# A change to a kernel

A Trainium2 kernel in raw Bass. Each change is traced through the code before it is run; then its result is given, and at the end why.

## The inputs

From the reference program:

~~~python
D_MODEL = 1024
BATCH = 1
SEQ = 512
DEPTH = 1
D_CONV = D_MODEL
CONV_WIDTH = 3
HEAD_DIM = 64
N_HEADS = D_MODEL // HEAD_DIM
N_KV_HEADS = N_HEADS // 8
GROUP = N_HEADS // N_KV_HEADS
WINDOW = 128
BLOCK = 128
N_BUCKETS = 32
MAX_DISTANCE = 128
D_FF = 4 * D_MODEL
EPS = 1e-6
NEG_INF = -1e30
Q_COLS = N_HEADS * HEAD_DIM
KV_COLS = N_KV_HEADS * HEAD_DIM
IN_COLS = 3 * D_CONV + Q_COLS + 2 * KV_COLS + 2 * D_MODEL
SPLITS = (D_CONV, 2 * D_CONV, 3 * D_CONV,
          3 * D_CONV + Q_COLS,
          3 * D_CONV + Q_COLS + KV_COLS,
          3 * D_CONV + Q_COLS + 2 * KV_COLS,
          3 * D_CONV + Q_COLS + 2 * KV_COLS + D_MODEL)
kernel_name = "hybrid_conv_swa_gated_block"
_drawn_inputs = setup_inputs
def setup_inputs(seed: int = 0) -> dict:
    key = jax.random.key(seed)
    ks = jax.random.split(key, 14)
    f32 = jnp.float32
    nrm = lambda k, shape, scale: jax.random.normal(k, shape, f32) * scale
    return {
        "x": nrm(ks[0], (BATCH, SEQ, D_MODEL), 1.0),
        "attn_norm_g": 1.0 + nrm(ks[1], (DEPTH, D_MODEL), 0.05),
        "w_in": nrm(ks[2], (DEPTH, D_MODEL, IN_COLS), D_MODEL ** -0.5),
        "conv_w": nrm(ks[3], (DEPTH, CONV_WIDTH, D_CONV), CONV_WIDTH ** -0.5),
        "w_conv_out": nrm(ks[4], (DEPTH, D_CONV, D_MODEL), D_CONV ** -0.5),
        "attn_sinks": nrm(ks[5], (DEPTH, N_HEADS), 0.5),
        "rel_bias": nrm(ks[6], (N_BUCKETS, N_HEADS), 0.5),
        "w_attn_out": nrm(ks[7], (DEPTH, Q_COLS, D_MODEL), Q_COLS ** -0.5),
        "w_o": nrm(ks[8], (DEPTH, D_MODEL, D_MODEL), D_MODEL ** -0.5),
        "mlp_norm_g": 1.0 + nrm(ks[9], (DEPTH, D_MODEL), 0.05),
        "w_up": nrm(ks[10], (DEPTH, D_MODEL, D_FF), D_MODEL ** -0.5),
        "w_down": nrm(ks[11], (DEPTH, D_FF, D_MODEL), D_FF ** -0.5),
        "final_norm_g": 1.0 + nrm(ks[12], (D_MODEL,), 0.05),
    }
def setup_inputs(seed=0):
    import zlib
    import numpy as np
    out = dict(_drawn_inputs(seed))
    spreads = {}
    factors = {'attn_sinks': 8.0}
    for name, (base, spread) in spreads.items():
        noise = np.random.default_rng([zlib.crc32(name.encode()), seed]).standard_normal(out[name].shape)
        drawn = base * np.exp(spread * noise) if base else spread * noise
        out[name] = __import__('jax').numpy.asarray(drawn.astype(out[name].dtype))
    for name, factor in factors.items():
        out[name] = (out[name] * factor).astype(out[name].dtype)
    return out
~~~

## The kernel

This version passes the check below. Parts that the changes do not touch are left out, as marked.

~~~python
from contextlib import ExitStack
import numpy as np
import concourse.bass as bass
from concourse import mybir
F32 = mybir.dt.float32
F32R = mybir.dt.float32r
ALU = mybir.AluOpType
ACT = mybir.ActivationFunctionType
P = 128
D = 1024
T = 512
KT = D // P
TB = T // P
HEADS, KV, HD = 16, 2, 64
# ... lines 15 to 18 left out
SCALE = HD ** -0.5
COL_B, COL_C, COL_X, COL_Q = 0, D, 2 * D, 3 * D
COL_KV = 4 * D
# ... lines 22 to 34 stand in the diff
    ratio = np.log(np.maximum(n, exact).astype(np.float32) / exact) / np.log(MAX_DIST / exact)
# ... lines 36 to 56 stand in the diff
    return s > WO and s % 2 == 1
# ... lines 58 to 74 left out
    before = [m for m in range(n) if slots[m] == slots[n]]
# ... lines 76 to 97 left out
def frees(engine, half, t):
    return sum(FREES[KINDS[x]][half] == engine for x in range(t + 1))
class Pass:
    def __init__(self, reg, first, end):
        self.reg, self.first, self.end = reg, first, end
def at(f, x, step, it):
    if isinstance(it, int):
        return f(x + step * it)
    v = [f(x + step * i) for i in range(it.first, it.end)]
    slope = v[1] - v[0]
    assert all(b - a == slope for a, b in zip(v, v[1:]))
    return it.reg * slope + (v[0] - slope * it.first)
def keys_of(n):
    return ((1,), P) if isinstance(n, int) and n == 0 else ((0, 1), 0)
def index(it):
    return it if isinstance(it, int) else it.reg
def first_of(it):
    return it if isinstance(it, int) else it.first
def build(nc, x, attn_norm_g, w_in, conv_w, w_conv_out, attn_sinks, rel_bias, w_attn_out, w_o,
          mlp_norm_g, w_up, w_down, final_norm_g, out):
    ctx = ExitStack()
    with ctx:
        base = -(-nc.sbuf_base // 64) * 64
        top = [base]
        def place(name, shape, dt=F32, offset=None):
            size = 4 * int(np.prod(shape[1:]))
            if offset is None:
                offset = top[0]
                top[0] = -(-(offset + size) // 64) * 64
            return nc.alloc_sbuf_tensor_at(name, shape, dt, offset=offset)
        ring_at = top[0]
        raw = [place(f"raw{i}", [P, 1024]) for i in range(4)]
        wgt = [place(f"wgt{i}", [P, 2, 2048], F32R) for i in range(3)]
# ... lines 131 to 134 left out
        qa = place("qa", [P, KT, T])
        y = place("y", [P, KT, T])
        one_at = top[0]
        bias = place("bias", [P, HEADS, 2 * P])
        qs = place("qs", [P, KT, 2, P], F32R)
        khi = place("khi", [P, KV, T], F32R)
        vnat = place("vnat", [P, TB, KV * HD])
        xn = place("xn", [P, TB, D], offset=one_at)
# ... lines 143 to 146 left out
        two_at = top[0]
        klo = place("klo", [P, KV, T], F32R)
# ... lines 149 to 161 left out
        ty_at = top[0]
        ty = place("ty", [P, 2, T])
        rbc = place("rbc", [P, TB, P], offset=ty_at + 4 * T)
        zc11, zc12, zc22 = (place(n, [P, 4, 2 * P], offset=o) for n, o in
# ... lines 166 to 172 stand in the diff
        home_at = [ring[7], ring[3], ring[1], ring[6], one[2], one[3], ring[4],
                   ring[1], qa_at + BUF, qa_at, ring[2], ring[7], ring[6], two[3], qa_at + 2 * BUF]
        high_at = [ring[5], ring[0]]
# ... lines 176 to 181 left out
        h2_sum = [place(f"h2_sum{i}", [P, 4, 2 * P], offset=o + BUF // 2) for i, o in enumerate(h2_at)]
        h2_a11, h2_a12, h2_a21, h2_a22 = (place(n, [P, 4, 2 * P], offset=o) for n, o in (
            ("h2_a11", h2_at[M5]), ("h2_a12", h2_at[M3]), ("h2_a21", h2_at[M7]), ("h2_a22", h2_at[N4] + BUF // 2)))
        hs_at = [qa_at + 2 * BUF, qa_at + 3 * BUF, two[3], two_at + 4 * KV * T + 4 * 8 * 2 * P]
        hs_hi = [place(f"hs_hi{i}", [P, 4, 2 * P], F32R, offset=o) for i, o in enumerate(hs_at)]
# ... lines 187 to 192 stand in the diff
        rbt = place("rbt", [HEADS, BUCKETS])
# ... lines 194 to 201 left out
        rms = place("rms", [P, 2, TB])
# ... lines 203 to 212 left out
        g1, g2 = 0, KT
        bias_rows = nc.dram_tensor("bias_rows", (HEADS, 3 * P), F32)
        h_sums = nc.dram_tensor("h_sums", (4, 2, P, 8 * P), F32)
        pair = [ctx.enter_context(nc.psum_tensor(f"pair{i}", [P, 2, T], F32)) for i in range(4)]
        bank = [pair[i // 2][:, i % 2, :] for i in range(8)]
        def region(s, i):
# ... lines 219 to 225 stand in the diff
        raw_in = [sem(f"raw_in{i}") for i in range(4)]
# ... lines 227 to 229 left out
        hi_ready, lo_ready = sem("hi_ready"), sem("lo_ready")
        half_ready = [sem(f"half_ready{j}") for j in range(2)]
        free_act = [sem(f"free_act{j}") for j in range(2)]
        free_dve = [sem(f"free_dve{j}") for j in range(2)]
        ident_step, zeroed, ext_step = sem("ident_step"), sem("zeroed"), sem("ext_step")
# ... lines 235 to 241 stand in the diff
                                                    ("qk_ready", "logits", "shift_ready", "exp_ready"))
# ... lines 243 to 248 left out
        hs_step, hs_split, hs_ready, hs_out = (sem(n) for n in ("hs_step", "hs_split", "hs_ready", "hs_out"))
# ... lines 250 to 276 left out
        def f32(ap):
            return ap.bitcast(F32)
        def cols(start, size):
            return bass.ds(start, size)
# ... lines 281 to 284 left out
        def weights(s, kh, nh):
            if s <= WO:
                w, row, col = (w_in, w_in, w_conv_out, w_attn_out, w_o)[s], 0, (COL_GC, COL_GA, 0, 0, 0)[s]
                kh = 1 - kh if s == WO else kh
            elif is_up(s):
                w, row, col = w_up, 0, D * ((s - WO) // 2)
            else:
                w, row, col = w_down, KT * ((s - WO) // 2 - 1), 0
            return w.rearrange("(k p) n -> p k n", p=P)[:, cols(row + 4 * kh, 4), col + 512 * nh:col + 512 * nh + 512]
# ... lines 294 to 299 stand in the diff
            return t[:, 4 * j:4 * j + 4, 2 * P * i:2 * P * i + 2 * P]
# ... lines 301 to 331 left out
        def four(r):
            return pair[r][:, :, :].rearrange("p a (b n) -> p (a b) n", b=2)
# ... lines 334 to 340 left out
        def _(sp):
            def load_chunk(c, step, it, src):
# ... lines 343 to 346 left out
                if backs[0] is not None:
                    wait_apart(sp, lo_ready, at(lambda v: v - min(backs) + 1, c, step, it))
                dst = raw[n][:, :].rearrange("p (k n) -> p k n", k=src.shape[1])
                sp.dma_start(dst, src).then_inc(raw_in[n], 16)
            def load_t(s, step, it, w, col):
# ... lines 352 to 375 stand in the diff
                sp.dma_start(home_rows(home_of(s, name)), weights(s, kh, nh)).then_inc(done, 16)
# ... lines 377 to 442 left out
        def _(pool):
            g = nc.gpsimd
            g.memset(ident[:, :], 0.0).then_inc(ident_step, 1)
# ... lines 446 to 449 left out
            pool.wait_ge(x_in[TB - 1], 16)
# ... lines 451 to 457 stand in the diff
            for b in range(BUCKETS):
                dist = np.flatnonzero(bucket == b)
                m0, n = 2 * P - 1 - int(dist[-1]), len(dist)
# ... lines 461 to 471 stand in the diff
                    g.affine_select(out=pt[:, part, 0, :], in_=pt[:, part, 1, :], compare_op=ALU.is_ge, fill=0.0, base=-P,
                                    pattern=[[0, 4], [1, P]], channel_multiplier=1).then_inc(pt_masked, 1)
            def add_t3(s):
                pool.wait_ge(b12_in, 16 * s) if s else pool.wait_ge(t3_base, 16)
                if s == GA:
                    pool.wait_ge(hs_in[HS.index(M7)], 32)
                pool.dma_start(home_rows(home_of(s, "T3")), weights(s, 1, 1), accum_op=ALU.add).then_inc(t3_in, 16)
# ... lines 479 to 514 left out
        def _(pe):
            mm = nc.tensor.matmul
            def transposed_strip(s, step, it, t, tstep, rhs, hooks={}):
                first = first_of(it)
                w = wgt[weight_slot(s + step * first)][:, :, :].rearrange("p c (k n) -> p c k n", k=KT)
                quarters = [(j, e) for j in range(2) for e in range(2)]
                for q, (j, e) in enumerate(quarters):
                    if e == 0 and t + tstep * first > 0:
                        who = FREES[KINDS[t - 1 + tstep * first]][j]
                        wait(pe, (free_act if who == "A" else free_dve)[j],
                             at(lambda v: frees(who, j, v), t - 1, tstep, it))
                    if j == 0:
                        wait(pe, lo_ready, at(lambda v: 2 * v + e + 1, s, step, it))
                    for k in range(4 * e, 4 * e + 4):
                        half = cols(j * P, P)
                        wh, wl = w[:, 0, k, half], w[:, 1, k, half]
                        mm(bank[j][:, :], wh, rhs[:, 0, k, :], start=(k == 0), stop=False)
                        mm(bank[j][:, :], wh, rhs[:, 1, k, :], start=False, stop=False)
                        last = mm(bank[j][:, :], wl, rhs[:, 0, k, :], start=False, stop=(k == KT - 1))
                    if e == 1:
                        last.then_inc(half_ready[j], 1)
                    for f in hooks.get(q, ()):
                        f()
# ... lines 538 to 559 left out
            def values(n, qd):
# ... lines 561 to 564 left out
                kg = qd // 2
                steps = [(kb, part) for kb in reversed(keys_of(n)[0]) for part in range(2)]
                for e, (kb, part) in enumerate(steps):
                    if e == 2:
                        wait(pe, pt_masked, 8 * n + (2 * qd - 6))
# ... lines 570 to 638 stand in the diff
# ... lines 639 to 643 left out
            def residual_transposes(i, j, r):
                for k in range(4):
                    for b in range(2):
                        last = nc.tensor.transpose(four(r)[:, k, b * P:(b + 1) * P],
# ... lines 648 to 824 left out
        def _(act):
# ... lines 826 to 831 left out
            def hi_chunks(s, step=0, it=0, chunks=(0, 1)):
                s1 = s + step * first_of(it)
                for e in chunks:
                    c, c1 = 2 * s + e, 2 * s1 + e
                    wait(act, raw_in[raw_slot(c1)], at(lambda v: 16 * raw_uses(v), c, 2 * step, it))
                    if e == 0:
                        slot_free(s - 2, step, it)
                    a(wgt[weight_slot(s1)][:, 0, 1024 * e:1024 * e + 1024], raw[raw_slot(c1)][:, :],
                      ACT.Copy).then_inc(hi_ready, 1)
            act.dma_start(prow[0:KT, :], attn_norm_g.rearrange("a (k p) -> (a k) p", p=P)).then_inc(rows_in, 16)
            act.dma_start(prow[KT:2 * KT, :], mlp_norm_g.rearrange("a (k p) -> (a k) p", p=P)).then_inc(rows_in, 16)
# ... lines 843 to 885 stand in the diff
                act.wait_ge(free_act[0], frees("A", 0, S_MIX - 1))
                for par in range(2):
                    half = slice(HD * par, HD * par + HD)
                    a(qs[half, :, par, ::-1], qa[half, :, cols(n * P, P)], ACT.Copy).then_inc(qs_hi, 1)
            def stage_values(n):
# ... lines 891 to 893 left out
                for kb in keys_of(n)[0]:
                    last = a(vs[:, kb, :, 0, :], block_values(n, kb), ACT.Copy)
# ... lines 896 to 909 left out
            def high_part(s, i):
# ... lines 911 to 918 left out
                elif n == 1:
                    act.wait_ge(lo_ready, 2 * S_OUT)
                else:
                    wait_used(act, *divmod(n - 2, 7))
                a(high[n % 2][:, :], home_raw[home_of(s, name)][:, :], ACT.Copy).then_inc(m_hi, 1)
            def mixer_block(n, it, before):
# ... lines 925 to 927 left out
                hi_chunks(S_MIX + 1, 3, it)
# ... lines 929 to 935 stand in the diff
                hi_chunks(S_MIX + 2, 3, it)
# ... lines 937 to 1232 left out
            act.dma_start(out[rows_of(3), 512:D], res[:, 3, 512:D]).then_inc(out_done, 16)
        @block.vector
        def _(dve):
            v = nc.vector
            def lo_chunks(s, step=0, it=0, chunks=(0, 1)):
                s1 = s + step * first_of(it)
                for e in chunks:
                    wait(dve, hi_ready, at(lambda w: 2 * w + e + 1, s, step, it))
# ... lines 1241 to 1328 stand in the diff
                    wait(dve, qs_hi, 2 * n + (par + 1))
                    v.tensor_tensor(qs[other, :, par, ::-1], qa[half, :, cols(n * P, P)], f32(qs[half, :, par, ::-1]),
                                    ALU.subtract).then_inc(qs_ready, 1)
# ... lines 1332 to 1365 left out
            def probs_lo(n, qd):
                wait(dve, pt_hi, 4 * n + (qd + 1))
                v.tensor_tensor(pt[:, 1, 1, :], bank[B_PT][:, :], f32(pt[:, 0, 1, :]), ALU.subtract).then_inc(pt_ready, 1)
            def attention_out(n, qd):
                wait_apart(dve, low_out, 4 * n + (qd + 1))
                for par in range(2):
                    hi, lo = (t[0:HD, 256 * par:256 * par + 256].rearrange("p (a n) -> p a n", a=2)[:, :, ::-1]
                              for t in (bank[B_PV], pv_low))
# ... lines 1374 to 1383 stand in the diff
                for i in (1, 0):
                    dve.wait_ge(conv1, n * 6 + (3 * j + 2 - i))
# ... lines 1386 to 1392 stand in the diff
            def sum_t2(s):
# ... lines 1394 to 1825 left out
~~~

## The check

Each version is built for the chip and then run in the instruction-level simulator with its race detector on. The run must end, and the outputs must be finite and agree with the reference within bounds. A version can fail by a data race, a semaphore race, a deadlock, NaN or inf, wrong values, a read of memory that it has not written, or a refusal by the build. The simulator fills memory that was never written with NaN and refuses most reads of bytes that still belong to an earlier tile.

## Change 1, to the kernel above

~~~diff
--- before.py
+++ after.py
@@ -22,13 +22,15 @@
 COL_GC = COL_KV + 2 * KV * HD
 COL_GA = COL_GC + D
 SC = 256
-S_KV, S_Q = 0, 1
-S_MIX = S_Q + 4
+S_KV = 0
+S_MIX = 1
 S_OUT = S_MIX + 3 * 4
 STAGES = 13
 GC, GA, CO, AO, WO = range(5)
 M1, N2, M6, M5, M7, M3, N4 = range(7)
 MOVING = ("B11", "B21", "T2", "T1", "T3", "B22", "T4")
+H_SUMS = {M6: 0, M5: 1, M7: 2, M3: 3}
+LATE_TILES = (0, 1, 4, 5, 2, 3, 6, 7)
 def t5_bucket(dist):
     n = np.maximum(dist, 0)
     exact = BUCKETS // 2
@@ -36,21 +38,19 @@
     large = np.minimum(exact + (ratio * (BUCKETS - exact)).astype(np.int32), BUCKETS - 1)
     return np.where(n < exact, n, large)
 def weight_slot(s):
-    if s < S_MIX:
-        return 0 if s == S_KV else (1, 2)[(s - S_Q) % 2]
+    if s == S_KV:
+        return 0
     return (1, 0, 2)[(s - S_MIX) % 3]
 def raw_slot(c):
-    if c < 2 * S_Q:
+    if c < 2 * S_MIX:
         return 2 + c
-    if c < 2 * S_MIX:
-        return (c - 2 * S_Q) % 4
     return (c - 2 * S_MIX) % 3
 def raw_uses(c):
     return sum(raw_slot(x) == raw_slot(c) for x in range(c + 1))
 def raw_back(c):
     return next((d for d in range(1, c + 1) if raw_slot(c - d) == raw_slot(c)), None)
-KINDS = (["kv"] + ["q"] * 4 + ["c", "x", "b"] * 4)
-FREES = {"kv": "AD", "q": "AD", "c": "AA", "x": "DD", "b": "DD"}
+KINDS = (["kv"] + ["c", "x", "b"] * 4)
+FREES = {"kv": "AD", "c": "AA", "x": "DD", "b": "DD"}
 def unit(s, i):
     return 7 * s + i
 def is_up(s):
@@ -166,7 +166,6 @@
                             (("zc11", ta_at), ("zc12", tz_at), ("zc22", ty_at)))
         m2_sum, m1_sum = (place(n, [P, 4, 2 * P], offset=o) for n, o in (("m2_sum", ta_at), ("m1_sum", tz_at)))
         gfin = place("gfin", [P, D], offset=ty_at)
-        diag = place("diag", [P, P], offset=ty_at)
         BUF = 4 * 2048
         ring = [ring_at + BUF * i for i in range(8)]
         one, two = ([o + BUF * i for i in range(4)] for o in (one_at, two_at))
@@ -187,6 +186,12 @@
         hs_lo = [place(f"hs_lo{i}", [P, 4, 2 * P], F32R, offset=o + BUF // 2) for i, o in enumerate(hs_at)]
         hs_sum = [place(f"hs_sum{i}", [P, 4, 2 * P], offset=o + BUF // 2) for i, o in enumerate(hs_at)]
         hs_part = place("hs_part", [P, 4, 2 * P], offset=hs_at[0])
+        pr_at = two_at + 4 * KV * T
+        q_at = {M1: ring[4], N2: ring[5], M6: pr_at, M5: one_at + BUF, M7: one[2], M3: ring[1], N4: pr_at}
+        ql_at = {**q_at, M1: ring[0], N2: one_at, M6: ring[0]}
+        q_raw = {i: place(f"q_raw{i}", [P, 2048], offset=o) for i, o in q_at.items()}
+        q_lo = {i: place(f"q_lo{i}", [P, 2048], F32R, offset=o) for i, o in ql_at.items()}
+        q_hi = [place(f"q_hi{i}", [P, 2048], F32R, offset=ring[6 + i]) for i in range(2)]
         g_hi, g_lo = (place(n, [P, 4, 2 * P], F32R, offset=one[3] + o) for n, o in (("g_hi", 0), ("g_lo", BUF // 2)))
         ident = place("ident", [P, P])
         pcol = place("pcol", [P, 5 * KT])
@@ -219,7 +224,9 @@
             chain, n2 = ((0, 1), (3, 0), (1, 3), (0, 1))[s] if s < WO else (0, 1) if is_up(s) else (1, 3)
             other = 3 if s == WO else 2
             return {N2: 2 if s == WO else n2, M5: other, M3: other}.get(i, chain)
-        B_SC, B_PT, B_PV, B_VT = 2, 4, 6, 7
+        B_SC, B_PT, B_PV, B_VT = 2, 4, 6, 3
+        B_KV, B_TILE = 2, 2
+        Q_REGION = {N2: 0, M5: 2, M3: 2}
         def sem(name):
             return ctx.enter_context(nc.semaphore(name))
         x_in = [sem(f"x_in{b}") for b in range(TB)]
@@ -235,7 +242,13 @@
         par_t, par_ready = sem("par_t"), sem("par_ready")
         sq_done, rms_step, xn_ready, xt_ready = sem("sq_done"), sem("rms_step"), sem("xn_ready"), sem("xt_ready")
         h_hi, h_ready = sem("h_hi"), sem("h_ready")
-        first_hi, first_lo = sem("first_hi"), sem("first_lo")
+        wide = sem("wide")
+        q_b11, q_b21, q_b22 = sem("q_b11"), sem("q_b21"), sem("q_b22")
+        q_t1_base, q_t1_in, q_t3_base, q_t3_in, q_t4_in, q_t2 = (
+            sem(n) for n in ("q_t1_base", "q_t1_in", "q_t3_base", "q_t3_in", "q_t4_in", "q_t2"))
+        q_high, q_low, q_prod = sem("q_high"), sem("q_low"), sem("q_prod")
+        q_c11, q_c12, q_c22, q_c21 = (sem(n) for n in ("q_c11", "q_c12", "q_c22", "q_c21"))
+        q_c11_base, q_c12_base, q_c22_base = (sem(n) for n in ("q_c11_base", "q_c12_base", "q_c22_base"))
         k_hi, vt_done, v_ready, conv1 = sem("k_hi"), sem("vt_done"), sem("v_ready"), sem("conv1")
         qs_hi, qs_ready, vs_hi, vs_ready = sem("qs_hi"), sem("qs_ready"), sem("vs_hi"), sem("vs_ready")
         qk_ready, logits, shift_ready, exp_ready = (sem(n) for n in
@@ -294,6 +307,7 @@
         def home_rows(home):
             return home_raw[home][:, :].rearrange("p (k n) -> p k n", k=4)
         HS = (M7, M6, M5, M3)
+        Q_ORDER = (M1, N2, M6, M5, M7, M3, N4)
         def corner(i, j):
             return res[:, 2 * i:2 * i + 2, 512 * j:512 * j + 512]
         def four_of(t, i, j):
@@ -352,24 +366,43 @@
                 v = w.rearrange("(k p) n -> p k n", p=P)
                 for a in range(2):
                     load_chunk(2 * s + a, 2 * step, it, v[:, 4 * a:4 * a + 4, cols(col, SC)])
-            for b in range(TB):
+            def q_weights(kh, nh, k0, n):
+                return w_in.rearrange("(k p) n -> p k n", p=P)[:, cols(4 * kh + k0, n), cols(COL_Q + 512 * nh, 512)]
+            def load_x(b):
                 sp.dma_start(xn[:, b, :], x[b * P:(b + 1) * P, :]).then_inc(x_in[b], 16)
+            def load_q_half(i, kh, e, done):
+                sp.dma_start(q_raw[i][:, 1024 * e:1024 * e + 1024].rearrange("p (k n) -> p k n", k=2),
+                             q_weights(kh, 0, 2 * e, 2)).then_inc(done, 16)
+            def load_q(i, kh, nh, done):
+                sp.dma_start(q_raw[i][:, :].rearrange("p (k n) -> p k n", k=4), q_weights(kh, nh, 0, 4)).then_inc(done, 16)
+            load_x(0)
+            load_x(1)
+            load_q_half(M1, 0, 0, q_b11)
+            load_q_half(M1, 0, 1, q_b11)
+            load_x(2)
+            load_x(3)
+            load_q_half(N2, 1, 0, q_b21)
+            load_q_half(N2, 1, 1, q_b21)
+            load_q(M7, 0, 1, q_t3_base)
             load_t(S_KV, 0, 0, w_in, COL_KV)
-            load_t(S_Q, 0, 0, w_in, COL_Q)
-            for i in range(1, 3):
-                load_t(S_Q + i, 0, 0, w_in, COL_Q + SC * i)
+            sp.wait_ge(xt_ready, 8)
+            load_q(M5, 0, 0, q_t1_base)
+            sp.wait_ge(lo_ready, 2)
+            load_q(M3, 1, 1, q_b22)
             sp.wait_ge(ext_step, 1 + BUCKETS)
             sp.dma_start(bias_rows[:, :], ext[:, :]).then_inc(bias_out, 16)
             sp.wait_ge(bias_out, 16)
-            sp.wait_ge(xt_ready, KT)
+            sp.wait_ge(q_prod, 6)
+            load_t(S_MIX, 3, 0, w_in, COL_C)
+            sp.wait_ge(q_prod, 8)
             band = bass.AP(bias_rows, 0, [[1, P], [3 * P, HEADS], [1, 2 * P]])
             sp.dma_start(bias[:, :, :], band).then_inc(bias_in, 16)
-            load_t(S_Q + 3, 0, 0, w_in, COL_Q + SC * 3)
-            with sp.Fori(0, 4) as n:
-                it = Pass(n, 0, 4)
-                load_t(S_MIX, 3, it, w_in, n * SC + COL_C)
-                load_t(S_MIX + 1, 3, it, w_in, n * SC + COL_X)
-                load_t(S_MIX + 2, 3, it, w_in, n * SC + COL_B)
+            sp.wait_ge(q_prod, 12)
+            for n in range(4):
+                if n:
+                    load_t(S_MIX, 3, n, w_in, n * SC + COL_C)
+                load_t(S_MIX + 1, 3, n, w_in, n * SC + COL_X)
+                load_t(S_MIX + 2, 3, n, w_in, n * SC + COL_B)
             def load_block(s, kh, nh):
                 name = f"B{kh + 1}{nh + 1}"
                 done = {"B11": b11_in, "B22": b22_in, "B12": b12_in, "B21": b21_in}[name]
@@ -451,7 +484,13 @@
             with nc.allow_non_contiguous_dma("a table of 32 x 16"):
                 pool.dma_start(rbt[:, :], rel_bias.rearrange("b h -> h b")).then_inc(table_in, 16)
             pool.dma_start(sink[:, :], bass.AP(attn_sinks.tensor, 0, [[0, P], [1, HEADS]])).then_inc(table_in, 16)
+            def add_q(i, kh, nh, done):
+                pool.dma_start(q_raw[i][:, :].rearrange("p (k n) -> p k n", k=4),
+                               w_in.rearrange("(k p) n -> p k n", p=P)[:, cols(4 * kh, 4), cols(COL_Q + 512 * nh, 512)],
+                               accum_op=ALU.add).then_inc(done, 16)
             g.memset(ext[:, :], NEG).then_inc(ext_step, 1)
+            pool.wait_ge(q_t3_base, 16)
+            add_q(M7, 1, 1, q_t3_in)
             pool.wait_ge(table_in, 16 * 2)
             pool.wait_ge(ext_step, 1)
             bucket = t5_bucket(np.arange(WINDOW))
@@ -461,11 +500,20 @@
                 g.tensor_copy(ext[:, m0:m0 + n], rbt[:, b:b + 1].to_broadcast([HEADS, n])).then_inc(ext_step, 1)
             for t in (tz[:, :, 0:2],):
                 g.memset(t, 0.0).then_inc(zeroed, 1)
-            for k in range(4):
-                pool.wait_ge(hs_ready, k + 1)
+            pool.wait_ge(q_t1_base, 16)
+            add_q(M5, 0, 1, q_t1_in)
+            def store_sum(i):
+                pool.wait_ge(hs_ready, H_SUMS[i] + 1)
+                k = HS.index(i)
                 for part, t in enumerate((hs_hi[k], hs_lo[k])):
                     pool.dma_start(h_sums[k, part, :, :], f32(t[:, :, :]).rearrange("p k n -> p (k n)")
                                    ).then_inc(hs_out, 16)
+            store_sum(M6)
+            pool.wait_ge(q_low, 5)
+            add_q(N4, 1, 0, q_t4_in)
+            store_sum(M5)
+            store_sum(M7)
+            store_sum(M3)
             def mask(n, qd):
                 for part, done in enumerate((pt_hi, pt_ready)):
                     pool.wait_ge(done, 4 * n + qd + 1)
@@ -570,69 +618,120 @@
                     last = mm(bank[B_PV][:, :], vs[:, kb, kg, :, :].rearrange("p a d -> p (a d)"), pt[:, part, kb, :],
                               start=(e == 0), stop=(e == len(steps) - 1))
                 last.then_inc(pv_ready, 1)
-            def x_transpose(b, k):
-                return nc.tensor.transpose(bank[k][:, b * P:(b + 1) * P], xn[:, b, k * P:(k + 1) * P], ident[:, :])
+            def tile_place(k):
+                return bank[B_TILE + k % 4][:, 2 * P * (k // 4):2 * P * (k // 4) + 2 * P]
+            def x_transposes(b):
+                pe.wait_ge(xn_ready, b + 1)
+                for n in range(4):
+                    for k in (n, n + 4):
+                        last = nc.tensor.transpose(tile_place(k)[:, P * (b % 2):P * (b % 2) + P],
+                                                   xn[:, b, k * P:(k + 1) * P], ident[:, :])
+                    if b % 2:
+                        last.then_inc(xt_ready, 1)
             def idle_transposes(n):
                 for _ in range(n):
                     nc.tensor.transpose(bank[KT - 2][:, 3 * P:T], ident[:, :], ident[:, :])
             pe.wait_ge(ident_step, 3)
             idle_transposes(28)
-            for b in range(2):
-                pe.wait_ge(xn_ready, b + 1)
-                for k in range(KT):
-                    x_transpose(b, k)
-                if b == 0:
-                    idle_transposes(4)
+            x_transposes(0)
             pe.wait_ge(rows_in, 16 * 3)
             nc.tensor.transpose(bank[KT - 1][:, T - 5 * KT:T], prow[:, :], ident[0:5 * KT, 0:5 * KT]).then_inc(par_t, 1)
-            idle_transposes(2)
-            pe.wait_ge(xn_ready, 3)
-            for k in range(KT):
-                if k == KT - 1:
-                    pe.wait_ge(par_ready, 1)
-                x_transpose(2, k)
-            pe.wait_ge(xn_ready, 4)
-            for k in range(KT):
-                mm(bank[k][:, T - P:T], xn[:, 3, k * P:(k + 1) * P], diag[:, :], start=True, stop=True).then_inc(xt_ready, 1)
-            def first_strip():
+            x_transposes(1)
+            idle_transposes(4)
+            def q_product(i, between={}):
+                at_ = Q_ORDER.index(i)
+                whi, wlo = (t[:, :].rearrange("p (k n) -> p k n", k=4) for t in (q_hi[at_ % 2], q_lo[i]))
+                if i in HS:
+                    ahi, alo = hs_hi[HS.index(i)][:, :, :], hs_lo[HS.index(i)][:, :, :]
+                else:
+                    ahi, alo = (four_of(h[:, part, :, :], *{M1: (0, 0), N2: (0, 1), N4: (1, 1)}[i]) for part in range(2))
+                acc = four(Q_REGION.get(i, 3))
+                for kind in range(3):
+                    w, a_ = ((whi, ahi), (whi, alo), (wlo, ahi))[kind]
+                    early_ = i in (M1, N2)
+                    if early_:
+                        order = [(k, f) for e in range(2) for k in (2 * e, 2 * e + 1) for f in range(4)] if kind < 2 else \
+                            [(k, f) for f in range(4) for k in range(4)]
+                    else:
+                        order = [(k, f) for f in range(4) for k in range(4)]
+                        if kind == 0:
+                            pe.wait_ge(q_high, at_ + 3)
+                        elif kind == 2:
+                            pe.wait_ge(q_low, at_ + 3)
+                        if i in HS:
+                            if kind < 2:
+                                pe.wait_ge((hs_split, hs_ready)[kind], H_SUMS[i] + 1)
+                    seen = 0
+                    for k, f in order:
+                        if early_ and k + 1 > seen:
+                            seen = k + 1
+                            if kind == 0:
+                                pe.wait_ge(h_hi, 4 * at_ + k + 1)
+                                if k % 2 == 0:
+                                    pe.wait_ge(q_high, 2 * at_ + k // 2 + 1)
+                            elif kind == 1:
+                                pe.wait_ge(h_ready, 4 * at_ + k + 1)
+                            elif k % 2 == 0:
+                                pe.wait_ge(q_low, 2 * at_ + k // 2 + 1)
+                        last = mm(acc[:, f, :], w[:, k, f * P:(f + 1) * P], a_[:, k, :],
+                                  start=(i in (M1, N2, M5) and kind == 0 and k == 0 and f % 2 == 0),
+                                  stop=(kind == 2 and k == 3), skip_group_check=True)
+                        if kind == 2 and k == 3 and f % 2 == 1:
+                            last.then_inc(q_prod, 1)
+                    if kind in between:
+                        between[kind]()
+            def late_transposes():
+                pe.wait_ge(h_ready, 8)
+                x_transposes(2)
+                x_transposes(3)
+            def kv_strip():
                 w = wgt[weight_slot(S_KV)][:, :, :].rearrange("p c (k n) -> p c k n", k=KT)
-                for k, j in [(k, j) for k in range(4) for j in range(2)] + [(k, j) for j in range(2) for k in range(4, KT)]:
-                    if j == 0 and k == 0:
-                        pe.wait_ge(first_lo, 1)
-                    elif j == 0 and k in (2, 4):
-                        pe.wait_ge(lo_ready, k // 2)
-                    pe.wait_ge(h_ready, max(k, j) + 1)
-                    half = cols((1 - j) * P, P)
-                    wh, wl = w[:, 0, k, half], w[:, 1, k, half]
-                    mm(bank[j][:, :], wh, h[:, 0, k, :], start=(k == 0), stop=False)
-                    mm(bank[j][:, :], wh, h[:, 1, k, :], start=False, stop=False)
-                    last = mm(bank[j][:, :], wl, h[:, 0, k, :], start=False, stop=(k == KT - 1))
-                    if k == KT - 1:
-                        last.then_inc(half_ready[j], 1)
-            first_strip()
+                for j in range(2):
+                    for at_, k in enumerate(LATE_TILES):
+                        if j == 0:
+                            pe.wait_ge(lo_ready, k // 4 + 1)
+                            pe.wait_ge(h_ready, 8 + max(at_, 2) + 1)
+                        half = cols((1 - j) * P, P)
+                        wh, wl = w[:, 0, k, half], w[:, 1, k, half]
+                        first, end = at_ == 0, at_ == KT - 1
+                        acc = bank[B_KV + j][:, :]
+                        mm(acc, wh, h[:, 0, k, :], start=first, stop=False)
+                        mm(acc, wh, h[:, 1, k, :], start=False, stop=False)
+                        last = mm(acc, wl, h[:, 0, k, :], start=False, stop=end)
+                    last.then_inc(half_ready[j], 1)
+            q_product(M1)
+            q_product(N2, {1: late_transposes})
+            kv_strip()
+            pe.wait_ge(q_c11_base, 1)
             def value_transposes():
                 pe.wait_ge(free_act[0], 1)
+                pe.wait_ge(free_dve[1], 1)
                 for b in range(TB):
                     last = nc.tensor.transpose(bank[B_VT][:, b * P:(b + 1) * P], ty[:, 1, b * P:(b + 1) * P],
                                                ident[:, :])
                 last.then_inc(vt_done, 1)
-            with pe.Fori(0, 2) as i:
-                it = Pass(i, 0, 2)
-                transposed_strip(S_Q, 2, it, 1, 2, h)
-                transposed_strip(S_Q + 1, 2, it, 2, 2, h)
+            q_product(M6)
+            q_product(M5)
+            pe.wait_ge(q_c12_base, 1)
+            q_product(M7)
             value_transposes()
+            pe.wait_ge(q_c22_base, 1)
+            q_product(M3)
+            pe.wait_ge(q_c22, 1)
+            q_product(N4)
+            pe.wait_ge(q_c11, 1)
             def mixer_block(n, it, before):
                 def on(f, m, qd):
                     return lambda: f(m, qd)
                 prev = before is not None
-                transposed_strip(S_MIX, 3, it, 5, 3, h, hooks={
+                transposed_strip(S_MIX, 3, it, S_MIX, 3, h, hooks={
                     1: [on(values, before, 2)] if prev else [],
                     2: [on(scores, n, 0)] + ([on(transpose_probs, before, 3)] if prev else [])})
-                transposed_strip(S_MIX + 1, 3, it, 6, 3, h, hooks={
+                transposed_strip(S_MIX + 1, 3, it, S_MIX + 1, 3, h, hooks={
                     0: ([on(values, before, 3)] if prev else []) + [on(scores, n, 1)],
                     2: [on(transpose_probs, n, 0)],
                     3: [on(scores, n, 2)]})
-                transposed_strip(S_MIX + 2, 3, it, 7, 3, h, hooks={
+                transposed_strip(S_MIX + 2, 3, it, S_MIX + 2, 3, h, hooks={
                     0: [on(values, n, 0)],
                     1: [on(transpose_probs, n, 1)],
                     2: [on(scores, n, 3)],
@@ -843,43 +942,82 @@
             act.dma_start(prow[2 * KT:5 * KT, :], conv_w.rearrange("a t (k p) -> (a t k) p", p=P)).then_inc(rows_in, 16)
             act.wait_ge(ident_step, 2)
             a(rms[:, 0, 0:1], eps[:, :], ACT.Sqrt)
-            for b in range(TB):
+            def root(b):
                 act.wait_ge(x_in[b], 16)
                 a(ta[:, :, :].rearrange("p a n -> p (a n)"), xn[:, b, :], ACT.Square,
                   accum_out=ssq[:, b:b + 1]).then_inc(sq_done, 1)
                 act.wait_ge(sq_done, b + 1)
                 a(rms[:, 0, b:b + 1], ssq[:, b:b + 1], ACT.Sqrt, bias=eps[:, :], scale=1.0 / D).then_inc(root_done, 1)
-            def first_weights(at_):
-                c = cols(512 * at_, 512)
-                act.wait_ge(raw_in[raw_slot(0)], 16)
-                a(wgt[weight_slot(S_KV)][:, 0, c], raw[raw_slot(0)][:, c], ACT.Copy).then_inc((first_hi, hi_ready)[at_], 1)
-            first_weights(0)
+            def q_high_half(i, e):
+                act.wait_ge(q_b11 if i == M1 else q_b21, 16 * (e + 1))
+                c = cols(1024 * e, 1024)
+                a(q_hi[Q_ORDER.index(i) % 2][:, c], q_raw[i][:, c], ACT.Copy).then_inc(q_high, 1)
+            def q_high_part(i):
+                at_ = Q_ORDER.index(i)
+                act.wait_ge({M6: q_t2, M5: q_t1_in, M7: q_t3_in, M3: q_b22, N4: q_t4_in}[i], 1 if i == M6 else 16)
+                act.wait_ge(q_prod, 2 * (at_ - 2) + 2)
+                a(q_hi[at_ % 2][:, :], q_raw[i][:, :], ACT.Copy).then_inc(q_high, 1)
+            def tile_of(k):
+                return bank[B_TILE + k % 4][:, 2 * P * (k // 4):2 * P * (k // 4) + 2 * P]
+            def tile_high(half, at_, k):
+                act.wait_ge(xt_ready, 4 * half + k % 4 + 1)
+                gain_ = pcol[:, g1 + k:g1 + k + 1]
+                t = cols(2 * P * half, 2 * P)
+                a(h[:, 0, k, t], tile_of(k), ACT.Copy, scale=gain_).then_inc(h_hi if not half else wide, 1)
+                if half:
+                    a(qa[:, k, t], tile_of(k), ACT.Copy, scale=gain_).then_inc(h_hi, 1)
+            root(0)
+            root(1)
+            q_high_half(M1, 0)
+            q_high_half(M1, 1)
             act.wait_ge(par_ready, 1)
-            for k in range(KT):
-                if k == 2:
-                    first_weights(1)
-                if k == KT // 2:
-                    hi_chunks(S_KV, chunks=(1,))
-                act.wait_ge(xt_ready, k + 1)
-                a(h[:, 0, k, :], bank[k][:, :], ACT.Copy, scale=pcol[:, g1 + k:g1 + k + 1]).then_inc(h_hi, 1)
-            hi_chunks(S_Q)
+            for k in range(4):
+                tile_high(0, k, k)
+            root(2)
+            for k in range(4, 8):
+                act.wait_ge(h_ready, k - 3)
+                tile_high(0, k, k)
+            q_high_half(N2, 0)
+            q_high_half(N2, 1)
+            root(3)
+            hi_chunks(S_KV)
+            for at_, k in enumerate(LATE_TILES):
+                if k // 4:
+                    act.wait_ge(h_ready, 8 + LATE_TILES.index(k - 4) + 1)
+                tile_high(1, at_, k)
+            def sum_high(i):
+                act.wait_ge(hs_step, {M7: 2, M6: 3, M5: 5, M3: 7}[i])
+                k = HS.index(i)
+                a(hs_hi[k][:, :, :], hs_sum[k][:, :, :], ACT.Copy).then_inc(hs_split, 1)
+            def q_copy(i, j, of, done, scale=1.0):
+                act.wait_ge(q_prod, 2 * Q_ORDER.index(of) + 2)
+                if i:
+                    act.wait_ge(hs_step, 3)
+                a(four_of(qa, i, j), four(Q_REGION.get(of, 3))[:, :, :], ACT.Copy, scale=scale).then_inc(done, 1)
+            q_copy(0, 0, M1, q_c11_base)
+            sum_high(M6)
+            q_high_part(M6)
             act.wait_ge(half_ready[0], 1)
-            a(ty[:, 1, :], bank[0][:, :], ACT.Copy).then_inc(free_act[0], 1)
+            a(ty[:, 1, :], bank[B_KV][:, :], ACT.Copy).then_inc(free_act[0], 1)
             act.wait_ge(half_ready[1], 1)
             for kg in range(KV):
                 for up in range(2):
-                    a(khi[HD * up:HD * up + HD, kg, :], bank[1][HD * kg:HD * kg + HD, :], ACT.Copy,
+                    a(khi[HD * up:HD * up + HD, kg, :], bank[B_KV + 1][HD * kg:HD * kg + HD, :], ACT.Copy,
                       scale=SCALE).then_inc(k_hi, 1)
-            def sum_high(k):
-                act.wait_ge(hs_step, (3, 5, 7, 9)[k])
-                a(hs_hi[k][:, :, :], hs_sum[k][:, :, :], ACT.Copy).then_inc(hs_split, 1)
-            for m in range(4):
-                hi_chunks(S_Q + 1 + m)
-                if m:
-                    sum_high(m - 1)
-                act.wait_ge(half_ready[0], 2 + m)
-                a(qa[:, 2 * m, :], bank[0][:, :], ACT.Copy).then_inc(free_act[0], 1)
-            sum_high(3)
+            sum_high(M5)
+            q_high_part(M5)
+            q_copy(0, 1, M6, q_c12_base, -1.0)
+            sum_high(M7)
+            q_high_part(M7)
+            q_copy(1, 1, M5, q_c22_base)
+            sum_high(M3)
+            q_high_part(M3)
+            q_high_part(N4)
+            hi_chunks(S_MIX)
+            q_copy(1, 0, N4, q_c21)
+            act.wait_ge(q_c11, 1)
+            act.wait_ge(q_c12, 1)
+            act.wait_ge(q_c22, 1)
             def stage_queries(n):
                 wait(act, qk_ready, 4 * n)
                 act.wait_ge(free_dve[1], frees("D", 1, S_MIX - 1))
@@ -929,7 +1067,7 @@
                 if before is not None:
                     lo_share(before, 2)
                 for j in range(2):
-                    act.wait_ge(half_ready[j], at(lambda v: v + 1, 5, 3, it))
+                    act.wait_ge(half_ready[j], at(lambda v: v + 1, S_MIX, 3, it))
                     a(ta[:, j, :], bank[j][:, :], ACT.Copy).then_inc(free_act[j], 1)
                     if j == 0 and before is not None:
                         probs_hi(before, 3)
@@ -1241,88 +1379,107 @@
                     w = wgt[weight_slot(s1)]
                     v.tensor_tensor(w[:, 1, 1024 * e:1024 * e + 1024], raw[raw_slot(2 * s1 + e)][:, :],
                                     f32(w[:, 0, 1024 * e:1024 * e + 1024]), ALU.subtract).then_inc(lo_ready, 1)
-            for b in range(TB):
+            def scale_x(b):
                 dve.wait_ge(root_done, b + 1)
                 v.reciprocal(rms[:, 1, b:b + 1], rms[:, 0, b:b + 1]).then_inc(rms_step, 1)
                 dve.wait_ge(rms_step, b + 1)
-                dst, src = (xn[:, b, :], xn[:, b, :]) if b < TB - 1 else (diag[:, :], ident[:, :])
-                v.tensor_scalar(dst, src, rms[:, 1, b:b + 1], None, ALU.mult).then_inc(xn_ready, 1)
-                if b == 2:
-                    dve.wait_ge(par_t, 1)
-                    v.tensor_copy(pcol[:, :], bank[KT - 1][:, T - 5 * KT:T]).then_inc(par_ready, 1)
-            def first_weights(at_):
-                dve.wait_ge((first_hi, hi_ready)[at_], 1)
-                c, w = cols(512 * at_, 512), wgt[weight_slot(S_KV)]
-                v.tensor_tensor(w[:, 1, c], raw[raw_slot(0)][:, c], f32(w[:, 0, c]), ALU.subtract
-                                ).then_inc((first_lo, lo_ready)[at_], 1)
-            first_weights(0)
-            for k in range(KT):
-                if k == 2:
-                    first_weights(1)
-                if k == KT // 2:
-                    lo_chunks(S_KV, chunks=(1,))
-                dve.wait_ge(h_hi, k + 1)
-                v.scalar_tensor_tensor(out=h[:, 1, k, :], in0=bank[k][:, :], scalar=pcol[:, g1 + k:g1 + k + 1],
-                                       in1=f32(h[:, 0, k, :]), op0=ALU.mult, op1=ALU.subtract).then_inc(h_ready, 1)
-            lo_chunks(S_Q)
-            for kg in range(KV):
-                src = slice(HD * kg, HD * kg + HD)
-                dve.wait_ge(k_hi, 2 * kg + 2)
-                for up in range(2):
-                    i = v.scalar_tensor_tensor(out=klo[HD * up:HD * up + HD, kg, :], in0=bank[1][src, :],
-                                               scalar=SCALE, in1=f32(khi[src, kg, :]), op0=ALU.mult,
-                                               op1=ALU.subtract)
-            i.then_inc(free_dve[1], 1)
+                v.tensor_scalar(xn[:, b, :], xn[:, b, :], rms[:, 1, b:b + 1], None, ALU.mult).then_inc(xn_ready, 1)
+            def q_low_half(i, e):
+                at_, c = Q_ORDER.index(i), cols(1024 * e, 1024)
+                dve.wait_ge(q_high, 2 * at_ + e + 1)
+                v.tensor_tensor(q_lo[i][:, c], q_raw[i][:, c], f32(q_hi[at_ % 2][:, c]), ALU.subtract).then_inc(q_low, 1)
+            def q_low_part(i):
+                at_ = Q_ORDER.index(i)
+                dve.wait_ge(q_high, at_ + 3)
+                if i == M6:
+                    dve.wait_ge(q_prod, 2)
+                v.tensor_tensor(q_lo[i][:, :], q_raw[i][:, :], f32(q_hi[at_ % 2][:, :]), ALU.subtract).then_inc(q_low, 1)
+            def tile_low(half, at_, k):
+                dve.wait_ge(h_hi, 8 * half + at_ + 1)
+                t = cols(2 * P * half, 2 * P)
+                src = bank[B_TILE + k % 4][:, 2 * P * (k // 4):2 * P * (k // 4) + 2 * P]
+                v.scalar_tensor_tensor(out=h[:, 1, k, t], in0=src, scalar=pcol[:, g1 + k:g1 + k + 1],
+                                       in1=f32(h[:, 0, k, t]), op0=ALU.mult, op1=ALU.subtract).then_inc(h_ready, 1)
+            scale_x(0)
+            scale_x(1)
+            dve.wait_ge(par_t, 1)
+            v.tensor_copy(pcol[:, :], bank[KT - 1][:, T - 5 * KT:T]).then_inc(par_ready, 1)
+            q_low_half(M1, 0)
+            for k in range(4):
+                tile_low(0, k, k)
+            q_low_half(M1, 1)
+            scale_x(2)
+            for k in range(4, 8):
+                tile_low(0, k, k)
+            q_low_half(N2, 0)
+            q_low_half(N2, 1)
+            scale_x(3)
+            lo_chunks(S_KV)
+            for at_, k in enumerate(LATE_TILES):
+                tile_low(1, at_, k)
             def h_part(part, i, j):
                 return f32(four_of(h[:, part, :, :], i, j))
             def step_done(n):
                 dve.wait_ge(hs_step, n)
             def h_s3():
-                v.tensor_tensor(hs_part[:, :, :], h_part(0, 0, 0), h_part(0, 1, 0), ALU.subtract).then_inc(hs_step, 1)
-                v.tensor_tensor(hs_sum[0][:, :, :], h_part(1, 0, 0), h_part(1, 1, 0), ALU.subtract).then_inc(hs_step, 1)
+                v.tensor_tensor(hs_part[:, :, :], h_part(0, 0, 0), four_of(qa, 1, 0), ALU.subtract).then_inc(hs_step, 1)
+                step_done(1)
+                v.tensor_tensor(hs_sum[0][:, :, :], hs_part[:, :, :], h_part(1, 0, 0), ALU.add).then_inc(hs_step, 1)
+            def h_s2():
                 step_done(2)
-                v.tensor_tensor(hs_sum[0][:, :, :], hs_part[:, :, :], hs_sum[0][:, :, :], ALU.add).then_inc(hs_step, 1)
-            def h_s2():
+                v.scalar_tensor_tensor(out=hs_sum[1][:, :, :], in0=four_of(qa, 1, 1), scalar=-1.0, in1=hs_sum[0][:, :, :],
+                                       op0=ALU.mult, op1=ALU.subtract).then_inc(hs_step, 1)
+            def h_s1():
                 step_done(3)
-                v.scalar_tensor_tensor(out=hs_sum[1][:, :, :], in0=h_part(0, 1, 1), scalar=-1.0, in1=hs_sum[0][:, :, :],
-                                       op0=ALU.mult, op1=ALU.subtract).then_inc(hs_step, 1)
+                v.tensor_tensor(hs_sum[2][:, :, :], h_part(0, 0, 0), hs_sum[1][:, :, :], ALU.add).then_inc(hs_step, 1)
                 step_done(4)
-                v.tensor_tensor(hs_sum[1][:, :, :], hs_sum[1][:, :, :], h_part(1, 1, 1), ALU.subtract).then_inc(hs_step, 1)
-            def h_s1():
-                step_done(5)
-                v.tensor_tensor(hs_sum[2][:, :, :], h_part(0, 0, 0), hs_sum[1][:, :, :], ALU.add).then_inc(hs_step, 1)
-                step_done(6)
                 v.tensor_tensor(hs_sum[2][:, :, :], hs_sum[2][:, :, :], h_part(1, 0, 0), ALU.add).then_inc(hs_step, 1)
             def h_s4():
-                step_done(5)
+                step_done(3)
                 v.tensor_tensor(hs_sum[3][:, :, :], h_part(0, 0, 1), hs_sum[1][:, :, :], ALU.add).then_inc(hs_step, 1)
-                step_done(8)
+                step_done(6)
                 v.tensor_tensor(hs_sum[3][:, :, :], hs_sum[3][:, :, :], h_part(1, 0, 1), ALU.add).then_inc(hs_step, 1)
-            def sum_low(k):
-                dve.wait_ge(hs_split, k + 1)
+            def sum_low(i):
+                dve.wait_ge(hs_split, H_SUMS[i] + 1)
+                k = HS.index(i)
                 v.tensor_tensor(hs_lo[k][:, :, :], hs_sum[k][:, :, :], f32(hs_hi[k][:, :, :]), ALU.subtract
                                 ).then_inc(hs_ready, 1)
-            def query_tile(m):
-                dve.wait_ge(half_ready[1], 2 + m)
-                v.tensor_copy(qa[:, 2 * m + 1, :], bank[1][:, :]).then_inc(free_dve[1], 1)
-            lo_chunks(S_Q + 1)
+            def q_sum_t2():
+                dve.wait_ge(q_t3_in, 16)
+                v.tensor_tensor(q_raw[M6][:, :], q_raw[M1][:, :], q_raw[M7][:, :], ALU.add).then_inc(q_t2, 1)
+            def q_add(i, j, of, base, done, op):
+                dve.wait_ge(base, 1)
+                dve.wait_ge(q_prod, 2 * Q_ORDER.index(of) + 2)
+                c = four_of(qa, i, j)
+                v.tensor_tensor(c, c, four(Q_REGION.get(of, 3)), op).then_inc(done, 1)
             h_s3()
-            query_tile(0)
-            lo_chunks(S_Q + 2)
             h_s2()
-            query_tile(1)
-            lo_chunks(S_Q + 3)
+            q_sum_t2()
+            sum_low(M6)
             h_s1()
+            q_low_part(M6)
+            sum_low(M5)
+            for kg in range(KV):
+                src = slice(HD * kg, HD * kg + HD)
+                dve.wait_ge(k_hi, 2 * kg + 2)
+                for up in range(2):
+                    i = v.scalar_tensor_tensor(out=klo[HD * up:HD * up + HD, kg, :], in0=bank[B_KV + 1][src, :],
+                                               scalar=SCALE, in1=f32(khi[src, kg, :]), op0=ALU.mult,
+                                               op1=ALU.subtract)
+            i.then_inc(free_dve[1], 1)
+            q_low_part(M5)
+            sum_low(M7)
             h_s4()
-            sum_low(0)
-            query_tile(2)
-            lo_chunks(S_Q + 4)
-            sum_low(1)
-            sum_low(2)
-            query_tile(3)
-            sum_low(3)
+            q_low_part(M7)
+            sum_low(M3)
+            q_add(0, 0, N2, q_c11_base, q_c11, ALU.add)
+            q_low_part(M3)
+            q_add(1, 1, M7, q_c22_base, q_c22, ALU.subtract)
             dve.wait_ge(vt_done, 1)
             v.tensor_copy(vnat[:, :, :], bank[B_VT][:, :].rearrange("p (b n) -> p b n", b=TB)).then_inc(v_ready, 1)
+            q_low_part(N4)
+            q_add(0, 1, M3, q_c12_base, q_c12, ALU.add)
+            lo_chunks(S_MIX)
             def stage_queries(n):
                 for par in range(2):
                     half, other = slice(HD * par, HD * par + HD), slice(HD - HD * par, 2 * HD - HD * par)
@@ -1374,10 +1531,10 @@
                     i = v.tensor_tensor(qa[HD * par:HD * par + HD, 2 * qd:2 * qd + 2, cols(n * P, P)], hi, lo, ALU.add)
                 i.then_inc(pv_out, 1)
             def conv(n, it, j):
-                dve.wait_ge(half_ready[j], at(lambda w: w + 1, 6, 3, it))
-                dve.wait_ge(free_act[j], at(lambda w: frees("A", j, w), 5, 3, it))
+                dve.wait_ge(half_ready[j], at(lambda w: w + 1, S_MIX + 1, 3, it))
+                dve.wait_ge(free_act[j], at(lambda w: frees("A", j, w), S_MIX, 3, it))
                 v.tensor_tensor(tz[:, j, 2:T + 2], bank[j][:, :], ta[:, j, :], ALU.mult).then_inc(free_dve[j], 1)
-                dve.wait_ge(free_dve[j], at(lambda w: frees("D", j, w), 6, 3, it))
+                dve.wait_ge(free_dve[j], at(lambda w: frees("D", j, w), S_MIX + 1, 3, it))
                 def tap(i):
                     return pcol[:, cols(n * 2 + (j + (2 + i) * KT), 1)]
                 v.tensor_scalar(ty[:, j, :], tz[:, j, 2:T + 2], tap(2), None, ALU.mult).then_inc(conv1, 1)
@@ -1386,7 +1543,7 @@
                     v.scalar_tensor_tensor(out=ty[:, j, :], in0=tz[:, j, i:T + i], scalar=tap(i), in1=ty[:, j, :],
                                            op0=ALU.mult, op1=ALU.add).then_inc(conv1, 1)
             def conv_gate(n, it, j):
-                dve.wait_ge(half_ready[j], at(lambda w: w + 1, 7, 3, it))
+                dve.wait_ge(half_ready[j], at(lambda w: w + 1, S_MIX + 2, 3, it))
                 wait(dve, conv1, n * 6 + (3 * j + 3))
                 v.tensor_tensor(y[:, cols(n * 2 + j, 1), :], bank[j][:, :].rearrange("p (a n) -> p a n", a=1),
                                 ty[:, j:j + 1, :], ALU.mult).then_inc(free_dve[j], 1)
~~~

### Trace

1. Hunks in order.
- Constants: the S_Q stages go, S_MIX=1; `H_SUMS` and `LATE_TILES` added; weight and raw slots renumbered.
- SBUF: `diag` dropped; `q_raw`, `q_lo`, `q_hi` laid over ring, one and two.
- PSUM: B_VT=3, B_KV=2, B_TILE=2, `Q_REGION`. New `q_*` semaphores.
- sp: loads of x, q blocks, KV, bias band, MIX weights.
- pool: `add_q` accumulates; `store_sum` order M6, M5, M7, M3.
- PE: tile transposes, `q_product`, `kv_strip`.
- ACT: tile copies into h and qa, q high parts, sum highs, region copies.
- DVE: tile lows, h sums, sum lows reordered, `q_add`.
- Mixer waits renumbered with S_MIX.

2. Slots. BUF is 8192 bytes. `raw` is 4 x 4 KiB, so ring[0] holds raw0,1 and ring[1] holds raw2,3. wgt0 is ring[2..3], wgt1 is ring[4..5], wgt2 is ring[6..7]. KV chunks 0,1 use raw 2,3 = ring[1]; M3's load into ring[1] waits `lo_ready` 2, after both KV lows. M1's low sits in ring[0], and M6's low there waits `q_prod` 2. MIX chunks go to raw 0,1 after `sp.wait_ge(q_prod, 6)`, when M6 is finished. Raw 2 is reloaded after `q_prod` 12, the end of M3. These close.

3. Does N2's low at one_at overwrite live x? It covers xn blocks 0,1. DVE has by then waited `h_hi` 8, which follows `xt_ready` 4, all eight tiles. M5's load covers xn 2,3 and waits `xt_ready` 8. The bias band (one[0..1]) waits `q_prod` 8, the end of M5. Closed.

4. `q_prod` gains 2 per product: M1 2, N2 4, M6 6, M5 8, M7 10, M3 12, N4 14. `q_high` is 2, 4, then 5 to 9, so `at_ + 3` at positions 2 to 6 is right. `q_low` follows the same count; pool's `q_low` 5 means M6's low was taken before N4 accumulates onto pr_at. ACT's read of pr_at came before `q_high` 5, on which that low waited. Closed.

5. PSUM. Tiles use banks 2 to 5, two tiles per bank. ACT on tile 4 waits `h_ready` 1, so DVE is done with tile 0 in bank 2. In the late half, tile 4 waits for 8+0+1=9. PE rewrites tiles only after `h_ready` 8. `kv_strip` starts in bank 2 at `h_ready` 11, after late tiles 0, 1, 4, the readers of bank 2. Bank 3 begins after j=0 has waited for 16. M1 in banks 6,7 starts after ACT passed `par_ready`, so the parameter read from bank 7 is done. No collision.

6. Signs. The scheme is Winograd with signed blocks: T1=B11+B12, T3=B12+B22, T2=B11+T3, T4=T2+B21. S3=A11-A21, S2=-A22-S3, S1=A11+S2, S4=A12+S2. C12 = -(M1+M6)+M5+M3 matches scale -1.0 and the ADD. C22 = M5-(M1+M6+M7) matches the SUBTRACT. C21 accumulates N4 in region 3. The algebra holds, provided the sums hold their intended values.

7. `hs_step`: S3 gives 1,2; S2 gives 3; S1 gives 4,5; S4 gives 6,7. `sum_high` waits 2, 3, 5, 7 agree. The split order M6, M5, M7, M3 agrees with `H_SUMS`. The late h high write increments `wide`, which no printed line waits on; DVE waits for the following qa copy's `h_hi`. ACT's queue is strict FIFO in the Trainium skill's PSUM page; the same pattern of one increment on the last instruction serves `vs` staging in passing code, so this is a small doubt only.

8. Does anything overwrite an h sum before its last reader? `hs_lo` is placed at `offset=o + BUF // 2`, and `hs_sum` at `offset=o + BUF // 2` too. For k=1 (M6) both start at qa_at + 3*BUF + 4096 and span 4 KiB. The low part therefore replaces the sum in place.
 The new DVE order is `h_s3()`, `h_s2()`, `q_sum_t2()`, `sum_low(M6)`, `h_s1()`. `sum_low(M6)` writes `hs_lo[1]` = S2 minus its rounded high part over `hs_sum[1]`. Then `h_s1` executes `v.tensor_tensor(hs_sum[2][:, :, :], h_part(0, 0, 0), hs_sum[1][:, :, :], ALU.add)`, needing the full S2. `h_s4` reads `hs_sum[1]` later still. In the old order `sum_low(1)` stood after `h_s4`, so the overlay was safe there.

9. What orders that overwrite with the read? `sum_low(M6)` increments `hs_ready`. The next instruction, `h_s1`, waits only `step_done(3)`, already met by `h_s2`. No DVE wait on `hs_ready` stands between. The Trainium skill's Vector engine page states that the DRAIN does not make a same-engine read-after-write safe without a semaphore or an intervening op. The kernel's style agrees: `dve.wait_ge(rms_step, b + 1)` and `step_done` stand before such reads. This is an unordered write and read of the same SBUF bytes, on every schedule.

10. If the pair were taken in program order, S1 would be A11 plus a rounding residue, and S4 would be A12 plus that residue, so C12 and C22 of q would be badly wrong. On a chip, wrong values are the second consequence.

11. Other places. PE M6 waits `q_c11_base`, M7 waits `q_c12_base`, M3 waits `q_c22_base`; each producer on ACT needs earlier products, and `q_c22_base`'s also `hs_step` 3. DVE `h_s3` reads A11's low, its own write, but ACT waited `h_ready` and DVE then waited ACT's `h_hi`, so it is ordered. `q_copy(1,1,...)` waits `hs_step` 3, after S2 read qa. ACT's `slot_free` body is left out. No deadlock appears.

12. Ranking: the overlay of `hs_lo[1]` on `hs_sum[1]` is certain. With the detector on, the missing wait between `sum_low(M6)` and `h_s1` should be met during the run, before any comparison of outputs. The forecast is a data race.

Verdict before the run: it fails with a data race (chance of passing: 4 in 100).

### Result

The version failed with a semaphore race.

~~~text
SemaphoreRace: Activation (I-5277) waits for semaphore $135 q_b11 >= 16, which can be met by SP (I-207) (incremented it to 16) and also by SP (I-208) (incremented it to 32): on hardware the wait may pass after either.
~~~

## Trying a fix

Activation's `q_high_half(M1, 0)` waits for `q_b11` >= 16. SP issues both M1 halves with no wait between them, and each DMA adds 16 to `q_b11`. Completions are unordered, so I-208 may supply part of that 16 while part of I-207's half is missing. The change set this off by passing one semaphore to both `load_q_half` calls; N2's `q_b21` has the same slip. Each half needs its own semaphore: waiting for 32 would lose the half-by-half start, and an SP wait would hold up later loads. Behind it stands trace step 8's fault: `hs_lo[1]` shares bytes with `hs_sum[1]`, so `sum_low(M6)` destroys S2 before `h_s1` and `h_s4` read it. Both must come first; their `hs_step` counts 4 to 7 keep their order.

~~~diff
--- before.py
+++ after.py
@@ -245,4 +245,5 @@
         wide = sem("wide")
         q_b11, q_b21, q_b22 = sem("q_b11"), sem("q_b21"), sem("q_b22")
+        q_b11_end, q_b21_end = sem("q_b11_end"), sem("q_b21_end")
         q_t1_base, q_t1_in, q_t3_base, q_t3_in, q_t4_in, q_t2 = (
             sem(n) for n in ("q_t1_base", "q_t1_in", "q_t3_base", "q_t3_in", "q_t4_in", "q_t2"))
@@ -379,9 +380,9 @@
             load_x(1)
             load_q_half(M1, 0, 0, q_b11)
-            load_q_half(M1, 0, 1, q_b11)
+            load_q_half(M1, 0, 1, q_b11_end)
             load_x(2)
             load_x(3)
             load_q_half(N2, 1, 0, q_b21)
-            load_q_half(N2, 1, 1, q_b21)
+            load_q_half(N2, 1, 1, q_b21_end)
             load_q(M7, 0, 1, q_t3_base)
             load_t(S_KV, 0, 0, w_in, COL_KV)
@@ -950,5 +951,5 @@
                 a(rms[:, 0, b:b + 1], ssq[:, b:b + 1], ACT.Sqrt, bias=eps[:, :], scale=1.0 / D).then_inc(root_done, 1)
             def q_high_half(i, e):
-                act.wait_ge(q_b11 if i == M1 else q_b21, 16 * (e + 1))
+                act.wait_ge(((q_b11, q_b11_end) if i == M1 else (q_b21, q_b21_end))[e], 16)
                 c = cols(1024 * e, 1024)
                 a(q_hi[Q_ORDER.index(i) % 2][:, c], q_raw[i][:, c], ACT.Copy).then_inc(q_high, 1)
@@ -1456,6 +1457,7 @@
             h_s2()
             q_sum_t2()
+            h_s1()
+            h_s4()
             sum_low(M6)
-            h_s1()
             q_low_part(M6)
             sum_low(M5)
@@ -1470,5 +1472,4 @@
             q_low_part(M5)
             sum_low(M7)
-            h_s4()
             q_low_part(M7)
             sum_low(M3)
~~~

Each of the four half loads now has a semaphore with one incrementer, so a wait for 16 names one DMA. S1 and S4 read the full S2, and `step_done(4)` and `step_done(6)` complete those reads before `sum_low(M6)` overwrites it. The waits of `sum_high` keep their counts, and no new cycle arises. Risks are two more semaphores in the total, the left-out consumers of `hs_out` with the new store order, and a further overlay hidden until now. Chance of passing: 70 in 100.

The patched version read memory that it had not written, or went out of bounds.

~~~text
RuntimeError: Attempt to read data for sbuf tensor q_raw6_169 (id: 126) accessed memory that's potentially conflicting with
  - q_raw2_165 (line 127, 
~~~

### A second try, on top of the first

The first fault is gone: the message names no semaphore, and another fault that it hid now shows. The message, cut after "line 127,", refuses a read through `q_raw6_169` of bytes that `q_raw2_165` holds. Index 6 is N4 and 2 is M6; `q_at` puts both at `pr_at`. `q_sum_t2` writes T2 as `q_raw[M6]`, and Pool's `add_q(N4, 1, 0, q_t4_in)` accumulates B21 onto it through `q_raw[N4]`, which reads bytes never written under that name. The address and `q_low` 5 are right; only the second tensor is wrong. Both keys must name one tensor. Aliasing the dictionary entry mends the accumulate, Activation's copy and Vector's subtraction together. The other accumulates, M7 and M5, keep the name of their base load.

~~~diff
--- before.py
+++ after.py
@@ -190,5 +190,6 @@
         q_at = {M1: ring[4], N2: ring[5], M6: pr_at, M5: one_at + BUF, M7: one[2], M3: ring[1], N4: pr_at}
         ql_at = {**q_at, M1: ring[0], N2: one_at, M6: ring[0]}
-        q_raw = {i: place(f"q_raw{i}", [P, 2048], offset=o) for i, o in q_at.items()}
+        q_raw = {i: place(f"q_raw{i}", [P, 2048], offset=o) for i, o in q_at.items() if i != N4}
+        q_raw[N4] = q_raw[M6]
         q_lo = {i: place(f"q_lo{i}", [P, 2048], F32R, offset=o) for i, o in ql_at.items()}
         q_hi = [place(f"q_hi{i}", [P, 2048], F32R, offset=ring[6 + i]) for i in range(2)]
~~~

T4 is now built in the tensor that already holds T2, so the accumulate reads bytes written under its own name, and no address, count or wait changes. M6's high copy and low subtraction both precede `q_low` 5, so T2 has no reader left when Pool adds to it. What remains open is a later overlay or the left-out `hs_out` consumers, which no run has reached yet. Chance of passing: 72 in 100.

The patched version passed the check.

The pass confirms separate half semaphores, the one T2/T4 tensor and the new DVE order together; no run tested the reorder alone, and the patched version was not run on a chip. The first diff removes the semaphore race and moves the overwrite of S2 after its readers; `sum_low(M6)` gives up its place before S1 and S4. The second diff leaves every address, count and wait as it was: the program does the same, and only the simulator's check on the tensor name is quiet. "Both must come first" is too strong: `hs_sum[1]` at a free address apart from `hs_lo[1]` would also serve. The `hs_out` doubt rested on left-out lines.

## Why change 1 failed

A wait below the full sum of unordered loads identifies none of them. The rule comes from the Trainium skill's DMA page: up to 16 engines each post +1 independently, and two DMAs in flight on one semaphore can fill the count from a mixture, which that page reports as stale data on trn2. A chip could therefore copy part of `q_raw[M1]` into `q_hi` before it landed. Before the change these half loads did not exist; the q weights came through `load_chunk`, which signals one `raw_in` semaphore per slot.

The second run shows the other rule: the simulator refuses most reads of bytes that belong to another tile, even at the same address. An in-place accumulate therefore has to read through the tensor that wrote the base, however well the two are ordered.

The trace in hindsight. No step visited the wait on `q_b11`. Step 4 counted `q_prod`, `q_high` and `q_low`, but not the semaphore feeding `q_high_half`; `16 * (e + 1)` beside the two loads showed the race.

Steps 8 to 10 named a real overlay by the code: `hs_lo[1]` shares its offset with `hs_sum[1]`, and `h_s1` and `h_s4` read the sum after `sum_low(M6)`. The patched version reads it first. No run got as far as comparing outputs with `sum_low(M6)` overwriting `hs_sum[1]` before `h_s1` and `h_s4` read it, so its outcome is not known. Step 12 ranked it first and named a data race, and the run reported a semaphore race.

Step 4 also closed N4 by order alone, and the first try's run refused that read.

Step 5 listed tile 1 as a reader of bank 2; only tiles 0 and 4 are there. Step 7 leaned on `vs` staging lines that are mostly left out.

To carry over. Where several DMAs add to one semaphore, check every wait below the full sum: unless the later DMA is ordered after that wait, or after the increments that the wait counts, 16 does not say which one has landed. Where tensors share an address, check also that each read, an accumulate's read of its destination included, goes through the tensor that last wrote the bytes.
